# A change to a kernel

A Trainium2 kernel in raw Bass for eight cores. Each change is traced through the code before it is run; then its result is given, and at the end why.

## The inputs

From the reference program:

~~~python
D_MODEL = 1024
BATCH = 8
SEQ = 2048
DEPTH = 1
DEC_BATCH = 16
DEC_SEQ = 2048
MIX_WIDTH = D_MODEL
RET_WIDTH = MIX_WIDTH // 2
SSM_WIDTH = MIX_WIDTH - RET_WIDTH
RET_HEADS = 4
RET_HEAD_DIM = RET_WIDTH // RET_HEADS
RET_CHUNK = 128
ROPE_BASE = 10000.0
SSM_GROUP = 16
SSM_GROUPS = SSM_WIDTH // SSM_GROUP
SSM_STATE = 64
DT_MIN = 1e-3
DT_MAX = 1e-1
D_FF = 2816
CONV_WIDTH = 3
EPS = 1e-6
IN_WIDTH = 4 * RET_WIDTH + SSM_WIDTH
def setup_inputs(seed: int = 0) -> dict:
    key = jax.random.key(seed)
    ks = jax.random.split(key, 24)
    f32 = jnp.float32
    nrm = lambda k, s, sc: jax.random.normal(k, s, f32) * sc
    n_idx = jnp.arange(SSM_STATE, dtype=f32)
    sdir = (DEPTH, 2, SSM_GROUPS)
    return {
        "x_prompt": jax.random.normal(ks[0], (BATCH, SEQ, D_MODEL), f32),
        "x_sample": jax.random.normal(ks[1], (DEC_BATCH, DEC_SEQ, D_MODEL), f32),
        "norm_mix": 1.0 + nrm(ks[2], (DEPTH, D_MODEL), 0.02),
        "w_in": nrm(ks[3], (DEPTH, D_MODEL, IN_WIDTH), D_MODEL ** -0.5),
        "ret_gn_gain": 1.0 + nrm(ks[4], (DEPTH, RET_WIDTH), 0.02),
        "s5_lambda_re": -0.5 + nrm(ks[5], sdir + (SSM_STATE,), 0.01),
        "s5_lambda_im": math.pi * n_idx + nrm(ks[6], sdir + (SSM_STATE,), 0.01),
        "s5_log_dt": jax.random.uniform(ks[7], sdir, f32, math.log(DT_MIN), math.log(DT_MAX)),
        "s5_B_re": nrm(ks[8], sdir + (SSM_STATE, SSM_GROUP), (2 * SSM_GROUP) ** -0.5),
        "s5_B_im": nrm(ks[9], sdir + (SSM_STATE, SSM_GROUP), (2 * SSM_GROUP) ** -0.5),
        "s5_C_re": nrm(ks[10], sdir + (SSM_GROUP, SSM_STATE), SSM_STATE ** -0.5),
        "s5_C_im": nrm(ks[11], sdir + (SSM_GROUP, SSM_STATE), SSM_STATE ** -0.5),
        "s5_D": nrm(ks[12], (DEPTH, SSM_WIDTH), 1.0),
        "s5_glu_w": nrm(ks[13], (DEPTH, SSM_WIDTH, SSM_WIDTH), SSM_WIDTH ** -0.5),
        "s5_glu_b": nrm(ks[14], (DEPTH, SSM_WIDTH), 0.01),
        "w_out": nrm(ks[15], (DEPTH, MIX_WIDTH, D_MODEL), MIX_WIDTH ** -0.5),
        "norm_ffn": 1.0 + nrm(ks[16], (DEPTH, D_MODEL), 0.02),
        "w_up": nrm(ks[17], (DEPTH, D_MODEL, 2 * D_FF), D_MODEL ** -0.5),
        "conv_w": nrm(ks[18], (DEPTH, CONV_WIDTH, 2 * D_FF), CONV_WIDTH ** -0.5),
        "conv_b": nrm(ks[19], (DEPTH, 2 * D_FF), 0.01),
        "w_down": nrm(ks[20], (DEPTH, D_FF, D_MODEL), D_FF ** -0.5),
        "norm_final": 1.0 + nrm(ks[21], (D_MODEL,), 0.02),
    }
~~~

## The kernel

This version passes the check below. Parts that the changes do not touch are left out, as marked.

~~~python
import math
import contextlib
import numpy as np
import concourse.bass as bass
import concourse.mybir as mybir
from concourse.alu_op_type import AluOpType as ALU
from concourse.bass_utils import run_bass_kernel_spmd
F32 = mybir.dt.float32
BF16 = mybir.dt.bfloat16
AF = mybir.ActivationFunctionType
EPS = 1e-6
L = 2048
DM = 1024
NSEQ = 3
NCORES = 8
DFF = 2816
NCT = 22
LN_G = [math.log(1.0 - 2.0 ** (-5.0 - h)) for h in range(4)]
G256 = [math.exp(256.0 * lg) for lg in LN_G]
LNSC = math.log(128.0 ** -0.5)
TWO_PI = 2.0 * math.pi
MAGIC = 12582912.0
SIN_SCALE = 6.283185
WIN_COLS = 3584
WIN = 410
WINDOWS = [(a, min(a + WIN, L)) for a in range(0, L, WIN)]
GROUPS = [(0, 1), (2, 3), (4,)]
TILES = [range(0, 6), range(6, 12), range(12, 16)]
RING = 1024
NPAIR = NCT // 2
NWU = 3
SCAN = [("in", j) for j in range(1, 8)] + [("across", j) for j in range(1, 16)] + [("carry", j) for j in range(7)]
SCAN_AT = {0: [2] * 4 + [1] * 16,
# ... lines 34 to 37 left out
FS_AT = {(3, 14): 0, (3, 15): 1, (3, 17): 2, (3, 18): 3, (4, 2): 4, (4, 3): 5, (4, 4): 6, (4, 5): 7}
class Sig:
    def __init__(self, nc, st, name, counts, step=1):
        self.sem = st.enter_context(nc.semaphore(name))
        self.name = name
        self.step = step
        self.n = 0
        self.old = counts.get(name)
        self.now = {}
        counts[name] = self.now
    def __call__(self, *key):
        self.n += self.step
        self.now[key] = self.n
        return self.sem, self.step
    def __getitem__(self, key):
        if not isinstance(key, tuple):
            key = (key,)
        if self.old is None:
            return self.sem, 1
        return self.sem, self.old[key]
class Mem:
    def __init__(self, big, cap):
        self.big = big
        self.cap = cap
        self.top = 0
        self.hw = 0
    def alloc(self, nbytes, dt=BF16, pattern=None, **kw):
        nbytes = (nbytes + 63) // 64 * 64
        off = self.top
        self.top += nbytes
        self.hw = max(self.hw, self.top)
        assert self.top <= self.cap, ("SBUF overflow", self.top, self.cap)
        ap = self.big[:, off // 2:(off + nbytes) // 2]
        if dt is F32:
            ap = ap.bitcast(F32)
        if pattern is not None:
            ap = ap.rearrange(pattern, **kw)
        return ap
def emit(nc, counts):
    def din(name, shape, dt=F32):
        return nc.dram_tensor(name, list(shape), dt, kind="ExternalInput").ap()
    x_d = din("x", [NSEQ, L, DM])
    y_d = nc.dram_tensor("y", [NSEQ, L, DM], F32, kind="ExternalOutput").ap()
# ... lines 81 to 100 left out
    wI = nc.dram_tensor("wI_s", [128, 8 * WIN_COLS], BF16).ap()
    wG = nc.dram_tensor("wG_s", [512, 512], BF16).ap()
    wO = nc.dram_tensor("wO_s", [DM, DM], BF16).ap()
    wU = nc.dram_tensor("wU_s", [128, NPAIR * 4096], BF16).ap()
    wD = nc.dram_tensor("wD_s", [DFF, DM], BF16).ap()
    x1_d = nc.dram_tensor("x1_s", [NSEQ, L, DM], F32).ap()
    s5taps = nc.dram_tensor("s5taps_s", [16, 32 * 496], BF16).ap()
    s5sum = nc.dram_tensor("s5sum_s", [128, 16384], BF16).ap()
    s5far = nc.dram_tensor("s5far_s", [128, 16384], BF16).ap()
    CAP = 207 * 1024
    with contextlib.ExitStack() as st:
        big = st.enter_context(nc.sbuf_tensor("big", [128, CAP // 2], BF16))
        ph = [st.enter_context(nc.psum_tensor("ph%d" % i, [128, 1024], F32)) for i in range(4)]
        M = Mem(big, CAP)
        def sig(name, step=1):
            return Sig(nc, st, name, counts, step)
        def pbf(i):
            return ph[i // 2][:, i % 2 * 512:(i % 2 + 1) * 512]
        def pbb(i):
            return pbf(i).bitcast(BF16)
        H0, H1 = slice(0, 64), slice(64, 128)
        ident = M.alloc(256)
        identc = M.alloc(256)
        identn = M.alloc(256)
        onesm = M.alloc(256)
        COS = M.alloc(4096)
        SINS = M.alloc(4096)
        Dm = M.alloc(4 * 384 * 4, F32, "p (h n) -> p h n", h=4)
        XI = M.alloc(4096, F32, "p (h n) -> p h n", h=4)
        ZFB = M.alloc(64, F32)
        cst = M.alloc(128, F32)
        gain = M.alloc(64, F32)
        glub = M.alloc(64, F32)
        cw = M.alloc(44 * 3 * 4, F32)[:, 0:132].rearrange("p (c k) -> p c k", k=3)
        cb = M.alloc(44 * 4, F32)
        MPr = M.alloc(9 * 128, F32, "p (q g) -> p q g", q=9)
        MPB = M.alloc(9 * 256, F32, "p (q r g) -> p q r g", q=9, r=2)
        stat = M.alloc(6 * 16 * 4, F32, "p (a i) -> p a i", a=6)
        MBASE = M.top
        def at(kb, nbytes, dt=BF16, pattern=None, **kw):
            M.top = MBASE + int(kb * 1024)
            return M.alloc(nbytes, dt, pattern, **kw)
        CE, CLSC, CMH = 0, 1, 2
        cvals = {CE: EPS, CLSC: LNSC, CMH: -0.5}
        for h in range(4):
            cvals[4 + h] = LN_G[h]
            cvals[8 + h] = 255.0 * LN_G[h] + LNSC
            cvals[12 + h] = 127.0 * LN_G[h] + LNSC
            cvals[16 + h] = 128.0 * LN_G[h] + LNSC
        M.top = MBASE
        identf = M.alloc(512, F32)
        pidx = M.alloc(64, F32)
        hi = M.alloc(64, F32)
        imod = M.alloc(64, F32)
        invf = M.alloc(64, F32)
        sgn = M.alloc(64, F32)
        nd = M.alloc(384 * 4, F32)
        nidx = M.alloc(1024, F32)
        sm = {}
# ... lines 160 to 166 left out
        EB = [M.alloc(2048, F32, "p (g t) -> p g t", g=32) for _ in range(2)]
        EC = [M.alloc(2048, F32, "p (g t) -> p g t", g=32) for _ in range(2)]
# ... lines 169 to 183 left out
        FB = [M.alloc(8192, BF16, "p (r m) -> p r m", r=2) for _ in range(2)]
        FC = [M.alloc(16384, F32, "p (r m) -> p r m", r=2) for _ in range(2)]
# ... lines 186 to 189 left out
        V = at(32, 16384, BF16, "p (i c) -> p i c", i=16)
# ... lines 191 to 193 left out
        UJ = at(48, 16384, BF16, "p (k g m) -> p k g m", k=2, g=32)
# ... lines 195 to 197 left out
        NX = 4
        AHEAD = 2
# ... lines 200 to 206 left out
        M.top = MBASE + 120 * 1024
        wq = [M.alloc(4096, BF16, "p (k n) -> p k n", k=8) for _ in range(2)]
        wg = M.alloc(2048, BF16, "p (k n) -> p k n", k=8)
        qT = M.alloc(4096)
        kT = M.alloc(4096)
        qf = M.alloc(4096)
        qb = M.alloc(4096)
# ... lines 214 to 219 left out
        Sm = M.alloc(8192, BF16, "p (c a n) -> p c a n", c=8, a=2)
# ... lines 221 to 225 left out
        WX = at(48, 32 * 384 * 2, BF16, "p (g m) -> p g m", g=32)
        YJ = at(128.5, 16384, BF16, "p (t c) -> p t c", t=16)
# ... lines 228 to 241 left out
        M.top = MBASE + 160 * 1024 + 512
        acc = [[M.alloc(WIN * 4, F32) for vg in range(2)] for sl in range(2)]
        glb = [M.alloc(WIN * 4, F32) for _ in range(2)]
        M.top = MBASE + 170 * 1024 + 512
        yo = [M.alloc(4096, F32) for _ in range(2)]
        junk3 = M.alloc(2048)
        c_cst, c_pool, c_et = sig("c_cst"), sig("c_pool"), sig("c_et")
        c_dve, c_act = sig("c_dve"), sig("c_act")
# ... lines 250 to 256 left out
        g_eps = sig("g_eps")
        a_ss, g_rs, v_hb, p_tr, a_hT, v_hT = sig("a_ss"), sig("g_rs"), sig("v_hb"), sig("p_tr"), sig("a_hT"), sig("v_hT")
        l_wv, p_v, a_V, v_V = sig("l_wv", 16), sig("p_v"), sig("a_V"), sig("v_V")
        l_wu, p_u, a_UJ, v_UJ = sig("l_wu", 16), sig("p_u"), sig("a_UJ"), sig("v_UJ")
        p_tru, a_Ub, v_Ub = sig("p_tru"), sig("a_Ub"), sig("v_Ub")
        l_ws, p_sum, a_Sx, v_Sx = [sig("l_ws%d" % i, 16) for i in range(2)], sig("p_sum"), sig("a_Sx"), sig("v_Sx")
        l_wq, l_wg = [sig("l_wq0", 16), sig("l_wq1", 16)], sig("l_wg", 16)
        p_grp, a_gs, v_r, g_rot, g_qf, g_qb = sig("p_grp"), sig("a_gs"), sig("v_r"), sig("g_rot"), sig("g_qf"), sig("g_qb")
        p_trk, a_K, p_kv, v_R, a_Rbf = sig("p_trk"), sig("a_K"), sig("p_kv"), sig("v_R"), sig("a_Rbf")
        p_sc, v_Sm, p_o, a_sq, p_mean = sig("p_sc"), sig("v_Sm"), sig("p_o"), sig("a_sq"), sig("p_mean")
        a_oln, a_ors, v_on, g_mixr, v_scan = sig("a_oln"), sig("a_ors"), sig("v_on"), sig("g_mixr"), sig("v_scan")
        g_fz, a_Fs, l_wx, l_wf = sig("g_fz"), sig("a_Fs"), sig("l_wx", 16), [sig("l_wf%d" % i, 16) for i in range(2)]
        p_y, a_YJ, v_YJ, p_try, a_yg = sig("p_y"), sig("a_YJ"), sig("v_YJ"), sig("p_try"), sig("a_yg")
        l_gluw, p_glu, a_gt, g_mixs, v_mixs = sig("l_gluw", 16), sig("p_glu"), sig("a_gt"), sig("g_mixs"), sig("v_mixs")
        l_wo, l_nf, l_xr = sig("l_wo", 16), sig("l_nf", 16), [sig("l_xr%d" % i, 16) for i in range(2)]
        p_op, v_x1, a_ss2, g_rs2, v_hb2 = sig("p_op"), sig("v_x1"), sig("a_ss2"), sig("g_rs2"), sig("v_hb2")
        p_tr2, a_h2T, st_x1 = sig("p_tr2"), sig("a_h2T"), [sig("st_x1%d" % i, 16) for i in range(3)]
        l_wup, l_wdn, l_nfb = [sig("l_wup%d" % i, 16) for i in range(NWU)], sig("l_wdn", 16), sig("l_nfb", 16)
        p_z, a_z, v_c1, v_c2 = sig("p_z"), sig("a_z"), sig("v_c1"), sig("v_c2")
        a_gl, g_aT, p_dn, v_x2, l_x1 = sig("a_gl"), sig("g_aT"), sig("p_dn"), sig("v_x2"), [sig("l_x1%d" % i, 16) for i in range(3)]
        a_ss3, g_rs3, v_yo, st_y = sig("a_ss3"), sig("g_rs3"), sig("v_yo"), [sig("st_y%d" % i, 16) for i in range(2)]
        UNIT_V, UNIT_U = 20480, 24576
        def unit_q(which, h):
            return (which * 4 + h) * 2048
        def unit_g(h):
            return 16384 + h * 1024
        def wI_unit(off, ncols):
            return wI[:, off:off + 8 * ncols].rearrange("p (k c) -> p k c", k=8)
        def w_in_cols(c0, ncols):
            return w_in_d.rearrange("(k p) c -> p k c", p=128)[:, :, c0:c0 + ncols]
        def done_by(a, v, n):
            return a if n % 2 == 0 else v
# ... lines 289 to 318 left out
        def sp_norm_ahead(sync, s):
            if s > 0:
                sync.wait_ge(*p_z[s - 1, GROUPS[-1][-1], NCT - 1, 1])
            for i in range(NX):
                sync.dma_start(out=xt[i], in_=x_d[s, i * 128:(i + 1) * 128, :]).then_inc(*l_xt[i](s, i))
                if i == 0:
                    sync.dma_start(out=nmixb, in_=nmix_d.partition_broadcast(128)).then_inc(*l_nm(s))
            if s > 0:
                sync.wait_ge(*g_aT[s - 1, GROUPS[-1][-1], NCT - 1])
            else:
                sync.wait_ge(*cv_v[0])
            sync.dma_start(out=wv, in_=wI_unit(UNIT_V, 512)).then_inc(*l_wv(s))
# ... lines 331 to 358 left out
        def sp_heads(sync, s):
            for h in range(1, 4):
                load_head(sync, s, h, "g")
                load_head(sync, s, h, "k")
                load_head(sync, s, h, "q")
# ... lines 364 to 392 left out
        def load_wup(sync, s, gi, cp):
            n = gi * NPAIR + cp
            if n >= NWU:
                pg, pc = divmod(n - NWU, NPAIR)
                sync.wait_ge(*p_z[s, GROUPS[pg][-1], pc * 2 + 1, 1])
            elif s == 0 and n == 0:
                sync.wait_ge(*cv_up[NPAIR - 1, 1])
            sync.dma_start(out=wup[n % NWU].rearrange("p k v n -> p (k v n)"), in_=wU[:, cp * 4096:(cp + 1) * 4096]).then_inc(*l_wup[n % NWU](s, n))
# ... lines 401 to 403 left out
            def load_x1(i):
                if i >= 3:
                    sync.wait_ge(*v_yo[s, i - 3])
                else:
                    sync.wait_ge(*st_x1[15 % 3][s, 15])
                    sync.wait_ge(*st_x1[14 % 3][s, 14])
                    sync.wait_ge(*st_x1[13 % 3][s, 13])
                sync.dma_start(out=x1[i % 3], in_=x1_d[s, i * 128:(i + 1) * 128, :]).then_inc(*l_x1[i % 3](s, i))
            def store_y(gi):
                for i in TILES[gi]:
                    sync.wait_ge(*v_yo[s, i])
                    sync.dma_start(out=y_d[s, i * 128:(i + 1) * 128, :], in_=yo[i % 2]).then_inc(*st_y[i % 2](s, i))
                    if i + 3 < 16:
                        load_x1(i + 3)
# ... lines 418 to 434 left out
        def pool_program(gpsimd):
# ... lines 436 to 442 left out
            gpsimd.iota(out=pidx[:, 0:1], pattern=[[0, 1]], base=0, channel_multiplier=1, allow_small_or_imprecise_dtypes=True).then_inc(*c_pool("pidx"))
            gpsimd.iota(out=lidx, pattern=[[1, 2048]], base=0, channel_multiplier=0, allow_small_or_imprecise_dtypes=True).then_inc(*c_pool("lidx"))
            gpsimd.iota(out=nd, pattern=[[1, 384]], base=-128, channel_multiplier=-1, allow_small_or_imprecise_dtypes=True).then_inc(*c_pool("nd"))
            gpsimd.iota(out=nidx, pattern=[[1, 256]], base=0, channel_multiplier=0, allow_small_or_imprecise_dtypes=True).then_inc(*c_pool("nidx"))
            gpsimd.dma_start(out=wI_unit(UNIT_V, 512), in_=w_in_cols(2560, 512)).then_inc(*cv_v(0))
            gpsimd.dma_start(out=wI_unit(UNIT_U, 512), in_=w_in_cols(3072, 512)).then_inc(*cv_u(0))
# ... lines 449 to 478 left out
        def rstd(gpsimd, squares, done, a, i):
            gpsimd.wait_ge(*squares)
            gpsimd.tensor_single_scalar(out=stat[:, a, i:i + 1], in_=stat[:, a, i:i + 1], scalar=EPS, op=ALU.add).then_inc(*g_eps(a, g_eps.n))
            gpsimd.wait_ge(g_eps.sem, g_eps.n)
            gpsimd.tensor_tensor(out=stat[:, a + 1, i:i + 1], in0=stat[:, a, i:i + 1], in1=cst[:, CMH:CMH + 1], op=ALU.pow).then_inc(*done)
        def convert_wup(gpsimd, cp, vg):
            dst = wU[:, cp * 4096:(cp + 1) * 4096].rearrange("p (k v n) -> p k v n", k=8, v=2)[:, :, vg, :]
            src = w_up_d.rearrange("(k p) n -> p k n", p=128)[:, :, vg * DFF + cp * 256:vg * DFF + (cp + 1) * 256]
            gpsimd.dma_start(out=dst, in_=src).then_inc(*cv_up(cp, vg))
# ... lines 488 to 502 left out
        def pool_rot(gpsimd, s, h, n):
# ... lines 504 to 508 left out
            if h > 0 and which:
                gpsimd.wait_ge(*v_Sm[s, h - 1, ui * 2 + 1])
            if h > 0 and not which:
                gpsimd.wait_ge(*p_o[s, h - 1, ui * 2 + 1])
            gpsimd.tensor_tensor(out=dst[:, tsl], in0=r1[rr], in1=r2[rr], op=ALU.add).then_inc(*g_rot(s, h, which, ui))
            if not which:
                q3 = qT[:, tsl].rearrange("p (j n) -> p j n", j=2)
                gpsimd.wait_ge(*g_rot[s, h, which, ui])
                gpsimd.tensor_tensor(out=qf[:, tsl].rearrange("p (j n) -> p j n", j=2), in0=q3,
                                     in1=XI[:, h, :].unsqueeze(1).to_broadcast([128, 2, 256]), op=ALU.mult).then_inc(*g_qf(s, h, ui))
                gpsimd.tensor_tensor(out=qb[:, tsl].rearrange("p (j n) -> p j n", j=2), in0=q3,
                                     in1=XI[:, h, ::-1].unsqueeze(1).to_broadcast([128, 2, 256]), op=ALU.mult).then_inc(*g_qb(s, h, ui))
        def pool_glu(gpsimd, s):
            gpsimd.wait_ge(*p_grp[s, 3, 19])
# ... lines 523 to 555 left out
        def act_program(scalar):
            act_setup(scalar)
            for s in range(NSEQ):
                act_norm(scalar, s)
                act_u(scalar, s)
                act_heads(scalar, s)
                act_s5out(scalar, s)
                act_outproj(scalar, s)
                act_ffn(scalar, s)
        def act_setup(scalar):
            scalar.wait_ge(*c_dve["imod"])
            scalar.activation(out=invf[:, 0:1], in_=imod[:, 0:1], func=AF.Exp, scale=-math.log(10000.0) / 64.0).then_inc(*c_act("invf"))
            scalar.wait_ge(*l_small["dt"][0])
            scalar.activation(out=sm["dt"], in_=sm["dt"], func=AF.Exp).then_inc(*c_act("dt"))
            scalar.wait_ge(*c_pool["nidx"])
            scalar.wait_ge(*c_cst[19])
            scalar.activation(out=nd, in_=nd, func=AF.Abs).then_inc(*c_act("nd"))
            scalar.wait_ge(*c_act["nd"])
            for h in range(4):
                scalar.activation(out=Dm[:, h, :], in_=nd, func=AF.Exp, scale=LN_G[h], bias=cst[:, CLSC:CLSC + 1]).then_inc(*c_act("Dm", h))
                scalar.activation(out=XI[:, h, :], in_=nidx, func=AF.Exp, scale=LN_G[h], bias=cst[:, 4 + h:5 + h]).then_inc(*c_act("XI", h))
                for a in range(2):
                    fb, bb = (8 + h, CLSC) if a == 0 else (12 + h, 16 + h)
                    scalar.activation(out=ZFB[:, h * 4 + a:h * 4 + a + 1], in_=pidx[:, 0:1], func=AF.Exp, scale=-LN_G[h], bias=cst[:, fb:fb + 1]).then_inc(*c_act("ZF", h, a))
                    scalar.activation(out=ZFB[:, h * 4 + 2 + a:h * 4 + 3 + a], in_=pidx[:, 0:1], func=AF.Exp, scale=LN_G[h], bias=cst[:, bb:bb + 1]).then_inc(*c_act("ZB", h, a))
            for k in ("sin", "cos"):
                scalar.wait_ge(*c_dve[k + "_arg"])
                scalar.activation(out=ta if k == "sin" else tb_, in_=ta if k == "sin" else tb_, func=AF.Sin, scale=SIN_SCALE).then_inc(*c_act(k))
            for q in range(4):
                for b in range(4):
                    scalar.wait_ge(*p_sT[q, b])
                    if q >= 2 and b == 0:
                        scalar.wait_ge(*st_sum[q % 2][q - 2])
                    scalar.activation(out=stgB[q % 2][:, b * 1024:(b + 1) * 1024], in_=pbb(b), func=AF.Copy).then_inc(*a_sT(q, b))
            for q in range(4):
                for r in range(2):
                    scalar.wait_ge(*c_dve["C", q, r])
                    if q >= 2 and r == 0:
                        scalar.wait_ge(*st_far[q % 2][q - 2])
                    scalar.activation(out=stgC[q % 2][:, r, :], in_=FC[q % 2][:, r, :], func=AF.Copy).then_inc(*a_far(q, r))
                for gl in range(8):
                    g = q * 8 + gl
                    scalar.wait_ge(*p_tap[g])
                    scalar.activation(out=taps[0:16, g, :], in_=pbf(4 + g % 4)[0:16, 0:496], func=AF.Copy).then_inc(*a_tap(g))
        def act_sq(scalar, s, i):
            scalar.wait_ge(*l_xt[i % NX][s, i])
            if i > 0:
                scalar.wait_ge(*a_ss[s, i - 1])
            elif s > 0:
                scalar.wait_ge(*g_aT[s - 1, GROUPS[-1][-1], NCT - 1])
            scalar.activation(out=junk, in_=xt[i % NX], func=AF.Square, scale=1.0 / 32.0, accum_out=stat[:, 0, i:i + 1]).then_inc(*a_ss(s, i))
        def act_norm(scalar, s):
            for i in range(18):
                if (AHEAD if s > 0 else 0) <= i < 16:
                    act_sq(scalar, s, i)
                if i >= 2 and i % 2 == 0:
                    t = i - 2
                    scalar.wait_ge(*p_tr[s, t])
                    scalar.activation(out=hT[:, :, t * 128:(t + 1) * 128], in_=pbb(t % 2).rearrange("p (k t) -> p k t", k=8), func=AF.Copy).then_inc(*a_hT(s, t))
                if i >= 3 and i % 2 == 1:
                    t = i - 3
                    scalar.wait_ge(*p_v[s, t])
                    scalar.activation(out=V[:, t, :], in_=pbf(2 + t % 2), func=AF.Copy).then_inc(*a_V(s, t))
        def act_u(scalar, s):
            for t in range(0, 16, 2):
                scalar.wait_ge(*p_u[s, t])
                scalar.activation(out=UJ[:, t // 8, :, (t % 8) * 16:(t % 8 + 1) * 16], in_=pbf(4 + t % 4).rearrange("p (g c) -> p g c", g=32), func=AF.Copy).then_inc(*a_UJ(s, t))
                if t >= 10:
                    act_ub(scalar, s, t - 10)
# ... lines 625 to 628 left out
            for b in range(16):
                scalar.wait_ge(*p_sum[s, b])
                scalar.activation(out=Sxj[H0, :, b * 2:b * 2 + 2, :].rearrange("p r g j -> p g r j"), in_=pbf(4 + b % 4)[H0, :].rearrange("p (g r j) -> p g r j", g=2, r=2), func=AF.Copy).then_inc(*a_Sx(s, b))
        def act_ub(scalar, s, m):
            kh, g8 = divmod(m, 4)
            scalar.wait_ge(*p_tru[s, m, 0])
            scalar.activation(out=Ub[:, kh, g8 * 8:g8 * 8 + 4, :].rearrange("p g j -> p (g j)"), in_=pbf(m % 2 * 2), func=AF.Copy).then_inc(*a_Ub(s, m))
        def act_heads(scalar, s):
            for hh in range(5):
                for n in range(20):
                    if hh < 4 and n < 4:
                        scalar.wait_ge(*p_grp[s, hh, n])
                        scalar.activation(out=mixT[:, hh, n * 512:(n + 1) * 512], in_=pbf((hh * 20 + n) % 4), func=AF.Silu).then_inc(*a_gs(s, hh, n))
                    if hh > 0:
                        act_ret(scalar, s, hh - 1, n)
                    if (hh, n) in FS_AT:
                        act_fs(scalar, s, FS_AT[hh, n])
        def act_ret(scalar, s, h, n):
            if n < 2:
                scalar.wait_ge(*p_trk[s, h, n])
                src = pbb(6 + n).rearrange("p (j a d) -> p j a d", j=4, a=2)
                for d, K in enumerate((Kf, Kb)):
                    for a in range(2):
                        scalar.activation(out=K[:, n * 8 + a:(n + 1) * 8:2, :], in_=src[:, :, a, :], func=AF.Copy,
                                          scale=ZFB[:, h * 4 + d * 2 + a:h * 4 + d * 2 + a + 1]).then_inc(*a_K(s, h, n, d, a))
            if 2 <= n < 9:
                r = n - 2
                scalar.wait_ge(*v_R[s, h, r])
                scalar.activation(out=Rbf[:, r, :, :].rearrange("p a e -> p (a e)"), in_=R32, func=AF.Copy).then_inc(*a_Rbf(s, h, r))
            if n in (11, 13, 15, 17):
                b4 = (n - 11) // 2
                scalar.wait_ge(*p_o[s, h, b4 * 2 + 1])
                if b4 >= 2:
                    scalar.wait_ge(*p_mean[s, h, b4 - 2])
                scalar.activation(out=sq[b4 % 2], in_=pbf(6 + b4 % 2), func=AF.Square).then_inc(*a_sq(s, h, b4))
            if n in (13, 15, 17, 19):
                b4 = (n - 13) // 2
                scalar.wait_ge(*p_mean[s, h, b4])
                if b4 > 0:
                    scalar.wait_ge(*v_on[s, h, b4 - 1])
                scalar.activation(out=sd, in_=pbf(4), func=AF.Ln, bias=cst[:, CE:CE + 1]).then_inc(*a_oln(s, h, b4))
                scalar.wait_ge(*a_oln[s, h, b4])
                scalar.activation(out=sd, in_=sd, func=AF.Exp, scale=-0.5).then_inc(*a_ors(s, h, b4))
        def act_fs(scalar, s, m):
            if m == 0:
                scalar.wait_ge(*v_scan[s, len(SCAN) - 1, 3])
            if m == 4:
                scalar.wait_ge(*p_grp[s, 3, 19])
            rows = slice(m // 2 * 16, m // 2 * 16 + 16)
            if m % 2 == 0:
                scalar.activation(out=Fs[H0, rows, 16:128], in_=Sxm[H0, rows, 0:112], func=AF.Copy).then_inc(*a_Fs(s, m, 0))
                scalar.activation(out=Fs[H0, rows, 1:16], in_=Sxm[H0, rows, 112:127], func=AF.Copy).then_inc(*a_Fs(s, m))
            else:
                scalar.activation(out=Fs[H1, rows, 0:112], in_=Sxm[H1, rows, 111::-1], func=AF.Copy).then_inc(*a_Fs(s, m, 0))
                scalar.activation(out=Fs[H1, rows, 112:127], in_=Sxm[H1, rows, 126:111:-1], func=AF.Copy).then_inc(*a_Fs(s, m))
        def act_s5out(scalar, s):
            for ct in range(5):
                for m in range(4):
                    if ct < 4 and m % 2 == 0:
                        n = ct * 4 + m
                        scalar.wait_ge(*p_y[s, n])
                        scalar.activation(out=YJ[:, :, n * 32:(n + 1) * 32].rearrange("p t (g c) -> p g t c", g=2),
                                          in_=pbf(n % 4).rearrange("p (g t c) -> p g t c", g=2, t=16), func=AF.Copy).then_inc(*a_YJ(s, n))
                    if ct > 0 and m >= 2:
                        th = m - 2
# ... lines 694 to 696 left out
            for n in range(16):
                ct = n % 4
                scalar.wait_ge(*p_glu[s, n])
                if n >= 4:
                    scalar.wait_ge(*(g_mixs if n % 2 else v_mixs)[s, n - 4])
                scalar.activation(out=gt[n % 4], in_=pbf(n % 4), func=AF.Sigmoid, bias=glub[:, ct:ct + 1]).then_inc(*a_gt(s, n))
        def act_outproj(scalar, s):
            for i in range(18):
                if i < 16:
                    scalar.wait_ge(*v_x1[s, i, 1])
                    if i > 0:
                        scalar.wait_ge(*a_ss2[s, i - 1])
                    scalar.activation(out=junk2, in_=x1[i % 3], func=AF.Square, scale=1.0 / 32.0, accum_out=stat[:, 2, i:i + 1]).then_inc(*a_ss2(s, i))
                if i >= 2:
                    t = i - 2
                    scalar.wait_ge(*p_tr2[s, t])
                    scalar.activation(out=h2T[:, :, t * 128:(t + 1) * 128], in_=pbb(4 + t % 2).rearrange("p (k t) -> p k t", k=8), func=AF.Copy).then_inc(*a_h2T(s, t))
        def act_ffn(scalar, s):
            if s == 0:
                scalar.wait_ge(*l_small["cw"][0])
                scalar.wait_ge(*l_small["cb"][0])
            def gelu(gi, k):
                grp = GROUPS[gi]
                c, w = k // len(grp), grp[k % len(grp)]
                a, b = WINDOWS[w]
                scalar.wait_ge(*v_c2[s, w, c, 1])
                if gi > 0 or k >= 2:
                    pg, pk = (gi, k - 2) if k >= 2 else (gi - 1, NCT * len(GROUPS[gi - 1]) - 2 + k)
                    scalar.wait_ge(*g_aT[s, GROUPS[pg][pk % len(GROUPS[pg])], pk // len(GROUPS[pg])])
                scalar.activation(out=glb[k % 2][:, 0:b - a], in_=acc[k % 2][1][:, 0:b - a], func=AF.Gelu_apprx_tanh).then_inc(*a_gl(s, w, c))
            def squares(gi):
                for i in TILES[gi]:
                    scalar.wait_ge(*v_x2[s, i])
                    if i > 0:
                        scalar.wait_ge(*a_ss3[s, i - 1])
                    scalar.activation(out=junk3, in_=x1[i % 3], func=AF.Square, scale=1.0 / 32.0, accum_out=stat[:, 4, i:i + 1]).then_inc(*a_ss3(s, i))
            for gi, grp in enumerate(GROUPS):
                for k, (c, w) in enumerate((c, w) for c in range(NCT) for w in grp):
                    a, b = WINDOWS[w]
                    off = 1 if a > 0 else 0
                    for vg in range(2):
# ... lines 738 to 742 left out
                        scalar.activation(out=acc[k % 2][vg][:, 0:b - a], in_=pbf((k % 2) * 2 + vg)[:, off:off + b - a], func=AF.Identity,
                                          scale=cw[:, ch, 1:2], bias=cb[:, ch:ch + 1]).then_inc(*a_z(s, w, c, vg))
                    if k > 0:
                        gelu(gi, k - 1)
# ... lines 747 to 753 left out
        def dve_program(vector):
            dve_rope_tables(vector)
            dve_s5_tables(vector)
            dve_s5_weights(vector)
            for s in range(NSEQ):
                dve_norm(vector, s)
                dve_u(vector, s)
                dve_heads(vector, s)
                dve_s5out(vector, s)
                dve_outproj(vector, s)
                dve_ffn(vector, s)
        def chained(vector, inst, *key):
            key = key or (c_dve.n,)
            inst.then_inc(*c_dve(*key))
            vector.wait_ge(c_dve.sem, c_dve.n)
        def dve_rope_tables(vector):
# ... lines 770 to 776 left out
            chained(vector, ops.tensor_scalar(out=sgn[:, 0:1], in0=hi[:, 0:1], scalar1=2.0, scalar2=-1.0, op0=ALU.mult, op1=ALU.add))
            vector.wait_ge(*c_act["invf"])
            chained(vector, ops.tensor_scalar(out=ta, in0=lidx, scalar1=invf[:, 0:1], scalar2=1.0 / TWO_PI, op0=ALU.mult, op1=ALU.mult))
            chained(vector, ops.tensor_single_scalar(out=tb_, in_=ta, scalar=0.25, op=ALU.add))
# ... lines 781 to 786 left out
        def dve_rope_last(vector):
            ops = vector
            vector.wait_ge(*c_act["sin"])
            chained(vector, ops.tensor_scalar(out=SINS, in0=ta, scalar1=sgn[:, 0:1], scalar2=None, op0=ALU.mult))
            vector.wait_ge(*c_act["cos"])
            chained(vector, ops.tensor_copy(out=COS, in_=tb_), "rope")
        def dve_s5_tables(vector):
            ops = vector
            def tt(out, in0, in1, op, *key):
                chained(vector, ops.tensor_tensor(out=out, in0=in0, in1=in1, op=op), *key)
            def ts(out, in_, scalar, op):
                chained(vector, ops.tensor_single_scalar(out=out, in_=in_, scalar=scalar, op=op))
            def stt(out, in0, scalar, in1, op0, op1):
                chained(vector, ops.scalar_tensor_tensor(out=out, in0=in0, scalar=scalar, in1=in1, op0=op0, op1=op1))
            lr, li, dt, t0, t1, t2 = (sm[n] for n in ("lr", "li", "dt", "t0", "t1", "t2"))
            AR, AI = sm["AR"], sm["AI"]
# ... lines 803 to 833 left out
            def cmul(orr, oii, ar, ai, br, bi):
                k = ar.shape[1]
                bb, ib = br.unsqueeze(1).to_broadcast([128, k, 32]), bi.unsqueeze(1).to_broadcast([128, k, 32])
                tt(cA[:, 0:k, :], ar, bb, ALU.mult)
                tt(cB[:, 0:k, :], ai, ib, ALU.mult)
                tt(orr, cA[:, 0:k, :], cB[:, 0:k, :], ALU.subtract)
                tt(cA[:, 0:k, :], ar, ib, ALU.mult)
                tt(cB[:, 0:k, :], ai, bb, ALU.mult)
                tt(oii, cA[:, 0:k, :], cB[:, 0:k, :], ALU.add)
# ... lines 843 to 847 left out
            AR, AI = PWr[:, 1, :], PWi[:, 1, :]
# ... lines 849 to 869 left out
            def tt(out, in0, in1, op, *key):
                chained(vector, ops.tensor_tensor(out=out, in0=in0, in1=in1, op=op), *key)
            def bc_g(ap):
                return ap[:, 0:32].unsqueeze(2).to_broadcast([128, 32, 16])
            def v4(ap):
                return ap.rearrange("p (g t c) -> p g t c", g=8, t=16)
            def bX(ap, q):
                return ap[:, q * 8:(q + 1) * 8, :].unsqueeze(2).to_broadcast([128, 8, 16, 16])
            def bE(ap, q):
                return ap[:, q * 8:(q + 1) * 8, :].unsqueeze(3).to_broadcast([128, 8, 16, 16])
# ... lines 880 to 920 left out
        def dve_hb(vector, s, i):
            if i == 0:
                vector.wait_ge(*l_nm[s])
            vector.wait_ge(*g_rs[s, i])
            if i >= 2:
                vector.wait_ge(*p_tr[s, i - 2])
            vector.scalar_tensor_tensor(out=hbs[i % 2], in0=xt[i % NX], scalar=stat[:, 1, i:i + 1], in1=nmixb, op0=ALU.mult, op1=ALU.mult).then_inc(*v_hb(s, i))
        def dve_norm(vector, s):
            for i in range(18):
                if (AHEAD if s > 0 else 0) <= i < 16:
                    dve_hb(vector, s, i)
                if 0 <= i - 1 < 16 and (i - 1) % 2 == 1:
                    vector.wait_ge(*p_tr[s, i - 1])
                    vector.tensor_copy(out=hT[:, :, (i - 1) * 128:i * 128], in_=pbb((i - 1) % 2).rearrange("p (k t) -> p k t", k=8)).then_inc(*v_hT(s, i - 1))
                if 0 <= i - 2 < 16 and (i - 2) % 2 == 1:
                    vector.wait_ge(*p_v[s, i - 2])
                    vector.tensor_copy(out=V[:, i - 2, :], in_=pbf(2 + (i - 2) % 2)).then_inc(*v_V(s, i - 2))
# ... lines 938 to 950 left out
        def dve_ub(vector, s, m):
            kh, g8 = divmod(m, 4)
            vector.wait_ge(*p_tru[s, m, 1])
            vector.tensor_copy(out=Ub[:, kh, g8 * 8 + 4:g8 * 8 + 8, :].rearrange("p g j -> p (g j)"), in_=pbf(m % 2 * 2 + 1)).then_inc(*v_Ub(s, m))
# ... lines 955 to 969 left out
        def dve_rot(vector, s, h, n):
            tb, part = divmod((n - 4) % 8, 2)
            ui = (n - 4) // 2
            dst, table = (r1, COS) if part == 0 else (r2, SINS)
            vector.wait_ge(*p_grp[s, h, n])
            if part == 0 and ui >= 2:
                vector.wait_ge(*g_rot[s, h, 1 - (ui - 2) // 4, (ui - 2) % 4])
            if part == 0 and ui < 2 and h > 0:
                vector.wait_ge(*g_rot[s, h - 1, 0, 2 + ui])
            vector.tensor_tensor(out=dst[ui % 2], in0=pbf((h * 20 + n) % 4), in1=table[:, tb * 512:(tb + 1) * 512], op=ALU.mult).then_inc(*v_r(s, h, n))
        def dve_ret(vector, s, h, n):
# ... lines 981 to 986 left out
                    vector.tensor_copy(out=R32, in_=pbf(4)[:, 0:256]).then_inc(*v_R(s, h, r))
                else:
                    vector.wait_ge(*a_Rbf[s, h, r - 1])
                    vector.scalar_tensor_tensor(out=R32, in0=R32, scalar=G256[h], in1=pbf(4)[:, 0:256], op0=ALU.mult, op1=ALU.add).then_inc(*v_R(s, h, r))
            if 2 <= n < 10:
                c = n - 2
                vector.wait_ge(*p_sc[s, h, c])
                if h > 0:
                    vector.wait_ge(*p_o[s, h - 1, c])
                for a in range(2):
                    inst = vector.tensor_tensor(out=Sm[:, c, a, :], in0=pbf(5)[:, a * 256:(a + 1) * 256], in1=Dm[:, h, 128 - 128 * a:384 - 128 * a], op=ALU.mult)
                inst.then_inc(*v_Sm(s, h, c))
            if n in (13, 15, 17, 19):
                b4 = (n - 13) // 2
                vector.wait_ge(*a_ors[s, h, b4])
                if b4 >= 2:
                    vector.wait_ge(*g_mixr[s, h, b4 - 2])
                elif h > 0:
                    vector.wait_ge(*g_mixr[s, h - 1, b4 + 2])
                vector.scalar_tensor_tensor(out=on[b4 % 2], in0=pbf(6 + b4 % 2), scalar=gain[:, h:h + 1], in1=sd, op0=ALU.mult, op1=ALU.mult).then_inc(*v_on(s, h, b4))
        def dve_scan(vector, s, m, o):
# ... lines 1008 to 1033 left out
        def dve_s5out(vector, s):
            for n in range(1, 16, 2):
                vector.wait_ge(*p_y[s, n])
                vector.tensor_copy(out=YJ[:, :, n * 32:(n + 1) * 32].rearrange("p t (g c) -> p g t c", g=2),
                                   in_=pbf(n % 4).rearrange("p (g t c) -> p g t c", g=2, t=16)).then_inc(*v_YJ(s, n))
            for n in range(0, 16, 2):
                tb, ct = divmod(n, 4)
                tsl = slice(tb * 512, (tb + 1) * 512)
                vector.wait_ge(*a_gt[s, n])
                vector.tensor_tensor(out=mixT[:, 4 + ct, tsl], in0=gt[n % 4], in1=yg[:, ct, tsl], op=ALU.mult).then_inc(*v_mixs(s, n))
# ... lines 1044 to 1062 left out
        def dve_ffn(vector, s):
# ... lines 1064 to 1079 left out
            for gi, grp in enumerate(GROUPS):
                for k, (c, w) in enumerate((c, w) for c in range(NCT) for w in grp):
# ... lines 1082 to 1086 left out
                    for vg in range(2):
                        A_ = acc[k % 2][vg]
# ... lines 1089 to 1091 left out
                    for vg in range(2):
                        A_ = acc[k % 2][vg]
# ... lines 1094 to 1102 left out
        def pe_program(tensor):
            pe_setup(tensor)
            for s in range(NSEQ):
                pe_norm(tensor, s)
                pe_u(tensor, s)
                pe_heads(tensor, s)
                pe_s5out(tensor, s)
                pe_outproj(tensor, s)
                pe_ffn(tensor, s)
# ... lines 1112 to 1207 left out
        def pe_heads(tensor, s):
            tensor.wait_ge(*a_V[s, 14])
            tensor.wait_ge(*v_V[s, 15])
            for hh in range(5):
                for n in range(20):
                    if hh < 4:
                        pe_group(tensor, s, hh, n)
                    if hh > 0:
                        pe_ret(tensor, s, hh - 1, n)
# ... lines 1217 to 1234 left out
        def pe_ret(tensor, s, h, n):
# ... lines 1236 to 1247 left out
            if 2 <= n < 9:
                r = n - 2
                if r == 0:
                    tensor.wait_ge(*a_K[s, h, 1, 1, 1])
                    if h > 0:
                        tensor.wait_ge(*a_oln[s, h - 1, 3])
                else:
                    tensor.wait_ge(*v_R[s, h, r - 1])
                for d, (K, c) in enumerate(((Kf, r), (Kb, 7 - r))):
                    for a in range(2):
                        inst = tensor.matmul(pbf(4)[:, d * 128:(d + 1) * 128], lhsT=K[:, c * 2 + a, :], rhs=V[:, c * 2 + a, hs], start=a == 0, stop=a == 1)
                inst.then_inc(*p_kv(s, h, r))
            if 2 <= n < 10:
                c = n - 2
                if c > 0:
                    tensor.wait_ge(*v_Sm[s, h, c - 1])
                elif h > 0:
                    tensor.wait_ge(*v_Sm[s, h - 1, 7])
                tensor.wait_ge(*g_rot[s, h, 0, c // 2])
                for a in range(2):
                    inst = tensor.matmul(pbf(5)[:, a * 256:(a + 1) * 256], lhsT=kT[:, (c * 2 + a) * 128:(c * 2 + a + 1) * 128], rhs=qT[:, c * 256:(c + 1) * 256], start=True, stop=True)
                inst.then_inc(*p_sc(s, h, c))
            if 10 <= n < 18:
                c = n - 10
                b4 = c // 2
                out = pbf(6 + b4 % 2)[:, (c % 2) * 256:(c % 2 + 1) * 256]
                csl = slice(c * 256, (c + 1) * 256)
                if c % 2 == 0 and b4 >= 2:
                    tensor.wait_ge(*v_on[s, h, b4 - 2])
                tensor.wait_ge(*v_Sm[s, h, c])
                tensor.wait_ge(*g_qb[s, h, c // 2])
                for a in range(2):
                    tensor.matmul(out, lhsT=V[:, c * 2 + a, hs], rhs=Sm[:, c, a, :], start=a == 0, stop=False)
                if c > 0:
                    tensor.wait_ge(*a_Rbf[s, h, c - 1])
                    inst = tensor.matmul(out, lhsT=Rbf[:, c - 1, 0, :], rhs=qf[:, csl], start=False, stop=c == 7)
                if c < 7:
                    tensor.wait_ge(*a_Rbf[s, h, 6 - c])
                    inst = tensor.matmul(out, lhsT=Rbf[:, 6 - c, 1, :], rhs=qb[:, csl], start=False, stop=True)
                inst.then_inc(*p_o(s, h, c))
            if n in (13, 15, 17, 19):
                b4 = (n - 13) // 2
                tensor.wait_ge(*a_sq[s, h, b4])
                if b4 > 0:
                    tensor.wait_ge(*a_oln[s, h, b4 - 1])
                else:
                    tensor.wait_ge(*v_R[s, h, 6])
                tensor.matmul(pbf(4), lhsT=onesm, rhs=sq[b4 % 2], start=True, stop=True).then_inc(*p_mean(s, h, b4))
        def pe_s5out(tensor, s):
            tensor.wait_ge(*v_r[s, 3, 19])
# ... lines 1298 to 1302 left out
            for ct in range(5):
# ... lines 1304 to 1317 left out
                if ct > 0:
                    tensor.wait_ge(*a_YJ[s, ct * 4 - 2])
                    tensor.wait_ge(*v_YJ[s, ct * 4 - 1])
                    for th in range(2):
                        if ct > 1:
                            tensor.wait_ge(*a_yg[s, ct - 2, th])
                        elif th == 0:
                            tensor.wait_ge(*a_oln[s, 3, 3])
                            tensor.wait_ge(*v_Sm[s, 3, 7])
                        else:
                            tensor.wait_ge(*v_on[s, 3, 3])
                        for t in range(8):
                            inst = tensor.matmul(pbf(4 + th * 2 + t // 4)[:, t % 4 * 128:(t % 4 + 1) * 128], lhsT=YJ[:, th * 8 + t, (ct - 1) * 128:ct * 128], rhs=identn, start=True, stop=True)
                        inst.then_inc(*p_try(s, ct - 1, th))
            tensor.wait_ge(*a_yg[s, 3, 1])
            tensor.wait_ge(*l_gluw[s])
            for n in range(16):
                tb, ct = divmod(n, 4)
                if n >= 4:
# ... lines 1337 to 1403 left out
def build_program():
    counts = {}
    emit(bass.Bass("TRN2", target_bir_lowering=False), counts)
    nc = bass.Bass("TRN2", target_bir_lowering=False)
    emit(nc, dict(counts))
    return nc
def _prep_weights(inp):
# ... lines 1411 to 1413 left out
    def swap(w):
        w4 = w.reshape(DM, 4, 2, 64)
        return np.ascontiguousarray(w4[:, :, ::-1, :]).reshape(DM, 512)
    def inter(w):
        a = w.reshape(DM, 4, 1, 128)
        b = swap(w).reshape(DM, 4, 1, 128)
        return np.concatenate([a, b], axis=2).reshape(DM, 1024)
    w_in_a = np.ascontiguousarray(np.concatenate([inter(q), inter(k), g, v, u], axis=1))
    def col(vec, n):
        return np.ascontiguousarray(np.asarray(vec, f).reshape(n, 128).T)
# ... lines 1424 to 1426 left out
    def st2(a):
        return np.ascontiguousarray(a.transpose(0, 2, 1).reshape(128, 32))
# ... lines 1429 to 1433 left out
    def b2(B):
        return np.ascontiguousarray(B.transpose(0, 2, 1, 3).reshape(128, 512))
    def c2(C):
        return np.ascontiguousarray(C.transpose(0, 3, 1, 2).reshape(128, 512))
    dsk = np.asarray(inp["s5_D"], f)[0]
    drep = np.ascontiguousarray(np.tile(dsk.reshape(32, 16).T, (8, 1)))
# ... lines 1440 to 1459 left out
_CACHE = {}
# ... lines 1461 to 1477 left out
~~~

## The check

Each version is built for the chip and then run in the instruction-level simulator with its race detector on. The run must end, and the outputs must be finite and agree with the reference within bounds. A version can fail by a data race, a semaphore race, a deadlock, NaN or inf, wrong values, a read of memory that it has not written, or a refusal by the build. The simulator fills memory that was never written with NaN and refuses most reads of bytes that still belong to an earlier tile.

## Change 1, to the kernel above

~~~diff
--- before.py
+++ after.py
@@ -107,7 +107,7 @@
     s5taps = nc.dram_tensor("s5taps_s", [16, 32 * 496], BF16).ap()
     s5sum = nc.dram_tensor("s5sum_s", [128, 16384], BF16).ap()
     s5far = nc.dram_tensor("s5far_s", [128, 16384], BF16).ap()
-    CAP = 207 * 1024
+    CAP = 207 * 1024 + 512
     with contextlib.ExitStack() as st:
         big = st.enter_context(nc.sbuf_tensor("big", [128, CAP // 2], BF16))
         ph = [st.enter_context(nc.psum_tensor("ph%d" % i, [128, 1024], F32)) for i in range(4)]
@@ -128,6 +128,7 @@
         Dm = M.alloc(4 * 384 * 4, F32, "p (h n) -> p h n", h=4)
         XI = M.alloc(4096, F32, "p (h n) -> p h n", h=4)
         ZFB = M.alloc(64, F32)
+        ZOD = M.alloc(64, F32)
         cst = M.alloc(128, F32)
         gain = M.alloc(64, F32)
         glub = M.alloc(64, F32)
@@ -147,6 +148,8 @@
             cvals[8 + h] = 255.0 * LN_G[h] + LNSC
             cvals[12 + h] = 127.0 * LN_G[h] + LNSC
             cvals[16 + h] = 128.0 * LN_G[h] + LNSC
+            cvals[20 + h] = -LN_G[h] + LNSC
+            cvals[24 + h] = -128.0 * LN_G[h] + LNSC
         M.top = MBASE
         identf = M.alloc(512, F32)
         pidx = M.alloc(64, F32)
@@ -263,7 +266,7 @@
         l_wq, l_wg = [sig("l_wq0", 16), sig("l_wq1", 16)], sig("l_wg", 16)
         p_grp, a_gs, v_r, g_rot, g_qf, g_qb = sig("p_grp"), sig("a_gs"), sig("v_r"), sig("g_rot"), sig("g_qf"), sig("g_qb")
         p_trk, a_K, p_kv, v_R, a_Rbf = sig("p_trk"), sig("a_K"), sig("p_kv"), sig("v_R"), sig("a_Rbf")
-        p_sc, v_Sm, p_o, a_sq, p_mean = sig("p_sc"), sig("v_Sm"), sig("p_o"), sig("a_sq"), sig("p_mean")
+        p_sc, v_Sm, a_So, p_o, a_sq, p_mean = sig("p_sc"), sig("v_Sm"), sig("a_So"), sig("p_o"), sig("a_sq"), sig("p_mean")
         a_oln, a_ors, v_on, g_mixr, v_scan = sig("a_oln"), sig("a_ors"), sig("v_on"), sig("g_mixr"), sig("v_scan")
         g_fz, a_Fs, l_wx, l_wf = sig("g_fz"), sig("a_Fs"), sig("l_wx", 16), [sig("l_wf%d" % i, 16) for i in range(2)]
         p_y, a_YJ, v_YJ, p_try, a_yg = sig("p_y"), sig("a_YJ"), sig("v_YJ"), sig("p_try"), sig("a_yg")
@@ -568,7 +571,7 @@
             scalar.wait_ge(*l_small["dt"][0])
             scalar.activation(out=sm["dt"], in_=sm["dt"], func=AF.Exp).then_inc(*c_act("dt"))
             scalar.wait_ge(*c_pool["nidx"])
-            scalar.wait_ge(*c_cst[19])
+            scalar.wait_ge(*c_cst[27])
             scalar.activation(out=nd, in_=nd, func=AF.Abs).then_inc(*c_act("nd"))
             scalar.wait_ge(*c_act["nd"])
             for h in range(4):
@@ -578,6 +581,7 @@
                     fb, bb = (8 + h, CLSC) if a == 0 else (12 + h, 16 + h)
                     scalar.activation(out=ZFB[:, h * 4 + a:h * 4 + a + 1], in_=pidx[:, 0:1], func=AF.Exp, scale=-LN_G[h], bias=cst[:, fb:fb + 1]).then_inc(*c_act("ZF", h, a))
                     scalar.activation(out=ZFB[:, h * 4 + 2 + a:h * 4 + 3 + a], in_=pidx[:, 0:1], func=AF.Exp, scale=LN_G[h], bias=cst[:, bb:bb + 1]).then_inc(*c_act("ZB", h, a))
+                    scalar.activation(out=ZOD[:, h * 2 + a:h * 2 + a + 1], in_=pidx[:, 0:1], func=AF.Exp, scale=LN_G[h] * (2 * a - 1), bias=cst[:, 20 + 4 * a + h:21 + 4 * a + h]).then_inc(*c_act("ZO", h, a))
             for k in ("sin", "cos"):
                 scalar.wait_ge(*c_dve[k + "_arg"])
                 scalar.activation(out=ta if k == "sin" else tb_, in_=ta if k == "sin" else tb_, func=AF.Sin, scale=SIN_SCALE).then_inc(*c_act(k))
@@ -655,6 +659,15 @@
                 r = n - 2
                 scalar.wait_ge(*v_R[s, h, r])
                 scalar.activation(out=Rbf[:, r, :, :].rearrange("p a e -> p (a e)"), in_=R32, func=AF.Copy).then_inc(*a_Rbf(s, h, r))
+            if 2 <= n < 10:
+                c = n - 2
+                scalar.wait_ge(*p_sc[s, h, c])
+                if h > 0:
+                    scalar.wait_ge(*p_o[s, h - 1, c])
+                for a in range(2):
+                    inst = scalar.activation(out=Sm[:, c, a, (1 - a) * 128:(2 - a) * 128], in_=pbf(6)[:, 128 * a:128 + 128 * a], func=AF.Copy,
+                                             scale=ZOD[:, h * 2 + a:h * 2 + a + 1])
+                inst.then_inc(*a_So(s, h, c))
             if n in (11, 13, 15, 17):
                 b4 = (n - 11) // 2
                 scalar.wait_ge(*p_o[s, h, b4 * 2 + 1])
@@ -993,9 +1006,8 @@
                 vector.wait_ge(*p_sc[s, h, c])
                 if h > 0:
                     vector.wait_ge(*p_o[s, h - 1, c])
-                for a in range(2):
-                    inst = vector.tensor_tensor(out=Sm[:, c, a, :], in0=pbf(5)[:, a * 256:(a + 1) * 256], in1=Dm[:, h, 128 - 128 * a:384 - 128 * a], op=ALU.mult)
-                inst.then_inc(*v_Sm(s, h, c))
+                vector.tensor_tensor(out=Sm[:, c, :, :].rearrange("p a (b n) -> p (a b) n", b=2)[:, ::3, :], in0=pbf(5)[:, 0:256].rearrange("p (x n) -> p x n", x=2),
+                                     in1=Dm[:, h, 128:256].unsqueeze(1).to_broadcast([128, 2, 128]), op=ALU.mult).then_inc(*v_Sm(s, h, c))
             if n in (13, 15, 17, 19):
                 b4 = (n - 13) // 2
                 vector.wait_ge(*a_ors[s, h, b4])
@@ -1261,11 +1273,17 @@
                 c = n - 2
                 if c > 0:
                     tensor.wait_ge(*v_Sm[s, h, c - 1])
-                elif h > 0:
-                    tensor.wait_ge(*v_Sm[s, h - 1, 7])
+                    tensor.wait_ge(*a_So[s, h, c - 1])
+                else:
+                    tensor.wait_ge(*a_K[s, h, 0, 1, 1])
+                    if h > 0:
+                        tensor.wait_ge(*v_Sm[s, h - 1, 7])
                 tensor.wait_ge(*g_rot[s, h, 0, c // 2])
+                tensor.wait_ge(*g_qb[s, h, c // 2])
                 for a in range(2):
-                    inst = tensor.matmul(pbf(5)[:, a * 256:(a + 1) * 256], lhsT=kT[:, (c * 2 + a) * 128:(c * 2 + a + 1) * 128], rhs=qT[:, c * 256:(c + 1) * 256], start=True, stop=True)
+                    for b, query in enumerate(((qT, qf), (qb, qT))[a]):
+                        inst = tensor.matmul(pbf(5 if a == b else 6)[:, a * 128:(a + 1) * 128], lhsT=kT[:, (c * 2 + a) * 128:(c * 2 + a + 1) * 128],
+                                             rhs=query[:, c * 256 + b * 128:c * 256 + (b + 1) * 128], start=True, stop=True)
                 inst.then_inc(*p_sc(s, h, c))
             if 10 <= n < 18:
                 c = n - 10
@@ -1274,7 +1292,10 @@
                 csl = slice(c * 256, (c + 1) * 256)
                 if c % 2 == 0 and b4 >= 2:
                     tensor.wait_ge(*v_on[s, h, b4 - 2])
+                elif c == 0:
+                    tensor.wait_ge(*a_So[s, h, 7])
                 tensor.wait_ge(*v_Sm[s, h, c])
+                tensor.wait_ge(*a_So[s, h, c])
                 tensor.wait_ge(*g_qb[s, h, c // 2])
                 for a in range(2):
                     tensor.matmul(out, lhsT=V[:, c * 2 + a, hs], rhs=Sm[:, c, a, :], start=a == 0, stop=False)
@@ -1324,6 +1345,7 @@
                         elif th == 0:
                             tensor.wait_ge(*a_oln[s, 3, 3])
                             tensor.wait_ge(*v_Sm[s, 3, 7])
+                            tensor.wait_ge(*a_So[s, 3, 7])
                         else:
                             tensor.wait_ge(*v_on[s, 3, 3])
                         for t in range(8):
~~~

### Trace

1. Hunks in order.
   - `CAP` grows by 512 bytes.
   - `ZOD`, 64 bytes F32, is allocated below `MBASE`.
   - `cvals` gains keys 20..27.
   - A semaphore `a_So` is added.
   - ScalarE setup waits for `c_cst[27]` and writes eight columns of `ZOD`.
   - `act_ret` gains, at n = 2..9, two copies from bank 6 into `Sm`.
   - `dve_ret` replaces two multiplies by one over bank 5, columns 0:256.
   - `pe_ret` issues four 128-column score matmuls into banks 5 and 6, using `qT`, `qf` and `qb`, with waits on `a_K`, `a_So` and `g_qb`.
   - The `p_o` block and `pe_s5out` gain waits on `a_So`.

2. Space. Bytes below `MBASE` in the new version: four masks 1024, `COS` and `SINS` 8192, `Dm` 6144, `XI` 4096, `ZFB` 64, `ZOD` 64, `cst` 128, `gain` and `glub` 128, `cw` 576, `cb` 192, `MPr` 1152, `MPB` 2304, `stat` 384. The total is 24448, against 24384 before. Every later offset is relative to `MBASE`, so the high-water mark moves by 64 while `CAP` moves by 512. The new `CAP` is 212480 bytes. The Trainium skill's SBUF page gives about 208 KiB usable, so a few hundred bytes remain.

3. Constants. `cst` holds 128/4 = 32 columns, so column 27 is inside. Does key 27 of `c_cst` exist? The memset loop is in the left-out part of `pool_program`. The old dictionary had 3 + 16 = 19 entries with column 3 missing, so an enumeration would end at key 18. The old key 19 therefore has to be the column number. The last inserted key is now 24 + 3 = 27, and it is also the largest, so the wait covers either order.

4. `ZOD` contents. Index `h * 2 + a` runs 0..7 within 16. For a = 0, the scale is −LN_G and the bias −LN_G + LNSC, giving g^(−1−p)·sc. For a = 1, the scale is +LN_G and the bias −128 LN_G + LNSC, giving g^(p−128)·sc. With h = 0, g = 31/32, both peak near 58, far from overflow.

5. Is the algebra right? `nd` is n − 128 − p in absolute value. The old weight for key tile a = 0 and query q was g^|q−p|, and for a = 1 it was g^|q−128−p|.
   - Off-diagonal a = 0, q = 128 + m: the distance is 128 + m − p. `XI` at n is g^(n+1), so `qf` carries g^(129+m). Times g^(−1−p) this gives g^(128+m−p).
   - a = 1, q = m: the distance is 128 + p − m. `qb` uses the reversed `XI`, g^(256−m). Times g^(p−128) this gives g^(128+p−m).
   - Diagonal: both blocks use `Dm[:, h, 128:256]`, which is g^|n−p|.

   All four match; the extra bf16 rounding of `qf` and `qb` is relative and small.

6. Do the block positions match? Matmul (a=0,b=0) goes to bank 5 columns 0:128, (0,1) to bank 6 columns 0:128, (1,0) to bank 6 columns 128:256, and (1,1) to bank 5 columns 128:256. ScalarE, a = 0: `Sm` columns 128:256 from bank 6 0:128. For a = 1, `Sm` columns 0:128 come from bank 6 128:256. The VectorE output views `Sm[:, c]` as four blocks ordered 00, 01, 10, 11; `[::3]` takes 0 and 3. Shapes are [128, 2, 128] throughout. All 512 columns of `Sm[:, c]` are written, so `p_o` reads no unwritten byte.

7. Operand rules. The multiply has one PSUM input. The ScalarE copy reads PSUM, writes bf16 to SBUF and takes an fp32 [128,1] scale pointer, all allowed. Each matmul has K = 128 and N = 128 inside one bank. Every one has start=True; each second start clears the bits of its bank but not the data, and nothing accumulates there, so the values stand.

8. Bank 6 over one head. At n = 0 the transposes fill it and ScalarE drains it with four `a_K` increments, the last being (n=0, d=1, a=1).
   - n = 2, c = 0: the new wait is `a_K[s, h, 0, 1, 1]`; the key/value block above has already waited for `a_K[s, h, 1, 1, 1]`.
   - n = 5, c = 3: the write waits for `a_So[s, h, 2]`, attached to the second copy, and for `v_Sm[s, h, 2]` for bank 5.
   - n = 9, c = 7: it waits for `a_So[s, h, 6]`.
   - n = 10: `p_o` with c = 0 writes bank 6 and takes the branch `elif c == 0` with `a_So[s, h, 7]`.

   Does c = 2 need the same? It writes bank 7, drained by `a_K` of n = 1. The c = 4 write of bank 6 waits for `v_on[s, h, 0]`. The waits before the transposes are left out, unchanged by the diff.

9. Simultaneous access. `p_sc` is attached to the last of four matmuls, and the TensorE page says matmuls complete in program order, so both readers start after all four. VectorE reads bank 5 while ScalarE reads bank 6: different banks. Their `Sm` writes are disjoint.

10. `qf` and `qb` are now read by the scores. Pool writes `g_rot`, then `qf`, then `qb`, and the score waits for `g_qb[s, h, c // 2]`. Each Q7 core works its own partitions in order, and completion of `qb` needs all cores, so `qf` is in place too. For overwriting, the next head's q write waits for `p_o[s, h, ui * 2 + 1]`, after the score reads on TensorE. The `kT` write waits for `v_Sm`, which waits for `p_sc`, after all four matmuls.

11. `Sm` reuse. ScalarE waits for `p_o[s, h-1, c]` when h > 0. With h = 0, is the region free of the previous phase? `p_sc` follows `g_qb`, which follows `v_r` on VectorE, hence after earlier VectorE and Pool work. Exact overlaps and some waits are left out; nothing printed shows an unordered access. The readers in `p_o` wait for both `v_Sm[s, h, c]` and `a_So[s, h, c]`.

12. Is `ZOD` visible to the first copy? Its writes precede the `sin` and `cos` activations on the same counter `c_act`. VectorE waits for `c_act["cos"]` before the rope table, rotations follow, then `g_qb`, `p_sc` and the copy. That chain orders it.

13. Can the engines block each other? Take n = 2: TensorE issues its group, then `p_kv` r = 0, then `p_sc` c = 0. VectorE does `v_R` and `v_Sm`; ScalarE does `Rbf` (needs `v_R[0]`) and then `a_So` (needs `p_sc[0]`). TensorE at n = 3 issues `p_kv` 1 on `v_R[0]`, then `p_sc` 1 on `v_Sm[0]` and `a_So[0]`. At n = 9 no `Rbf` exists and `a_So` 7 needs `p_sc` 7 and, when h > 0, the earlier `p_o[s, h - 1, 7]`. On Pool, `g_qb` comes right after the `g_rot` already awaited, with only that own wait between. ScalarE's `FS` copies at (4, 2) wait for `p_grp[s, 3, 19]`, issued a whole head earlier. There is no cycle.

14. `pe_s5out`: the added `a_So[s, 3, 7]` is met before `p_o` of head 3 and cannot block.

15. Weighing: no fault was found. The riskiest new access is the score write into bank 6 between the transposes and the outputs, closed by `tensor.wait_ge(*a_K[s, h, 0, 1, 1])`, the `a_So[s, h, c - 1]` waits and `elif c == 0`. The residual doubt is an unseen ordering on the `Sm` region at h = 0. The forecast is a pass.

Verdict before the run: it passes the check (chance of passing: 86 in 100).

### Result

The version passed the check. It also gave the right result on a Trainium2 chip.

## Why change 1 passed

A near version failed with a data race:

~~~text
PsumBankConflict: PSUM bank conflict (core 0): Activation READ(ph2) and the earlier DVE READ(ph2) both use PSUM bank 5, partitions 0-31, and nothing orders them: the earlier instruction is DVE instruction #296 and engine Activation is only synchronized with DVE instructions through #295.
Prior Instruction I-8545 : DVE TensorTensor out=[dt.bfloat16@big_set+97472:[[106240, 128], [384, 2], [1, 128]]] in=[dt.float32@ph2_set+512:[[1024, 128], [384, 2], [1, 128]], dt.float32@big_set+2432:[[53120, 128], [0, 2], [1, 128]]] op=AluOpType.mult  update:S[v_Sm]++1
[cut]
~~~

From that version to this one (the hunks that bear on the fault; one other is left out):

~~~diff
--- before.py
+++ after.py
@@ -666,5 +666,5 @@
                     scalar.wait_ge(*p_o[s, h - 1, c])
                 for a in range(2):
-                    inst = scalar.activation(out=Sm[:, c, a, (1 - a) * 128:(2 - a) * 128], in_=pbf(5)[:, 128 + 128 * a:256 + 128 * a], func=AF.Copy,
+                    inst = scalar.activation(out=Sm[:, c, a, (1 - a) * 128:(2 - a) * 128], in_=pbf(6)[:, 128 * a:128 + 128 * a], func=AF.Copy,
                                              scale=ZOD[:, h * 2 + a:h * 2 + a + 1])
                 inst.then_inc(*a_So(s, h, c))
@@ -1007,5 +1007,5 @@
                 if h > 0:
                     vector.wait_ge(*p_o[s, h - 1, c])
-                vector.tensor_tensor(out=Sm[:, c, :, :].rearrange("p a (b n) -> p (a b) n", b=2)[:, ::3, :], in0=pbf(5).rearrange("p (x n) -> p x n", x=4)[:, ::3, :],
+                vector.tensor_tensor(out=Sm[:, c, :, :].rearrange("p a (b n) -> p (a b) n", b=2)[:, ::3, :], in0=pbf(5)[:, 0:256].rearrange("p (x n) -> p x n", x=2),
                                      in1=Dm[:, h, 128:256].unsqueeze(1).to_broadcast([128, 2, 128]), op=ALU.mult).then_inc(*v_Sm(s, h, c))
             if n in (13, 15, 17, 19):
@@ -1275,12 +1275,13 @@
                     tensor.wait_ge(*v_Sm[s, h, c - 1])
                     tensor.wait_ge(*a_So[s, h, c - 1])
-                elif h > 0:
-                    tensor.wait_ge(*v_Sm[s, h - 1, 7])
-                    tensor.wait_ge(*a_So[s, h - 1, 7])
+                else:
+                    tensor.wait_ge(*a_K[s, h, 0, 1, 1])
+                    if h > 0:
+                        tensor.wait_ge(*v_Sm[s, h - 1, 7])
                 tensor.wait_ge(*g_rot[s, h, 0, c // 2])
                 tensor.wait_ge(*g_qb[s, h, c // 2])
                 for a in range(2):
                     for b, query in enumerate(((qT, qf), (qb, qT))[a]):
-                        inst = tensor.matmul(pbf(5)[:, a * 256 + b * 128:a * 256 + (b + 1) * 128], lhsT=kT[:, (c * 2 + a) * 128:(c * 2 + a + 1) * 128],
+                        inst = tensor.matmul(pbf(5 if a == b else 6)[:, a * 128:(a + 1) * 128], lhsT=kT[:, (c * 2 + a) * 128:(c * 2 + a + 1) * 128],
                                              rhs=query[:, c * 256 + b * 128:c * 256 + (b + 1) * 128], start=True, stop=True)
                 inst.then_inc(*p_sc(s, h, c))
~~~

The most fragile place is the pair of score readers. Both engines wait for the same `p_sc[s, h, c]`, and neither waits for the other, so they may run at the same time. They are safe because of `pbf(5 if a == b else 6)`: VectorE reads the diagonal blocks from `pbf(5)[:, 0:256]`, ScalarE the off-diagonal ones from `pbf(6)`. The PSUM page of the Trainium skill gives the rule: two engines may not access one bank and quadrant at once, read against read included, even at disjoint columns.

The near version shows what the split prevents. There all four products lay in bank 5. VectorE read `x=4` blocks `::3`, the `ph2_set+512` operand with step 384 in the message, and ScalarE read columns `128 + 128 * a:256 + 128 * a`. The message names an Activation read and I-8545, a DVE read, both on bank 5, with DVE ordered only through #295 and the read being #296.

Moving half the scores to bank 6 needs that bank drained first. Before c = 0 the `a_K[s, h, 0, 1, 1]` wait names that, though the wait for the later count `a_K[s, h, 1, 1, 1]` in the key/value block above already implies it; afterwards the `a_So[s, h, c - 1]` waits provide it.

The trace in hindsight. The forecast was right, and step 9 decided it: "VectorE reads bank 5 while ScalarE reads bank 6".

Step 4 is false in "both peak near 58". g^-128 at g = 31/32 is about 58, but `LNSC` multiplies it by 128^-0.5, so `ZOD` peaks near 5.1.

Step 13 is false in "issued a whole head earlier". `p_grp[s, 3, 19]` comes at (3, 19) and the copy at (4, 2), three slots later. The no-cycle finding stands.

Step 3 rests in part on the unprinted constant loop, step 8 on the unprinted waits before the transposes, and step 11 on unprinted `Sm` overlaps. The pass settles those doubts for this build, and the result on the chip was right.

To carry over. When one PSUM product is split between two engines that wait only for the same matmul, check that their reads use different banks or different quadrants, because disjoint columns of one bank and quadrant still collide. Then check that the newly used bank is drained before its first write.
